# A change to a kernel

A Trainium2 kernel in raw Bass. Each change is traced through the code before it is run; then its result is given, and at the end why.

## The inputs

From the reference program:

~~~python
D_MODEL = 1024
BATCH = 1
SEQ = 1024
DEPTH = 1
N_MEM = 256
D_MIX = D_MODEL
D_A = D_MIX // 4
D_B = D_MIX // 4
D_C = D_MIX // 2
H_A = 4
H_B = 4
H_C = 4
DH_A = D_A // H_A
DH_B = D_B // H_B
DH_C = D_C // H_C
CHUNK = 128
CONV_B = 31
CONV_C = 4
CONV_F = 3
N_XHEADS = 4
DH_X = D_MODEL // N_XHEADS
D_FF = ((8 * D_MODEL // 3 + 255) // 256) * 256
D_IN = 2 * D_A + 2 * D_B + 2 * D_C + 2 * H_C
RMS_EPS = 1e-6
LN_EPS = 1e-5
CHUNK_2 = 64
D_MIX_2 = D_MODEL
SWA_HEAD_DIM = 64
SWA_HEADS = (D_MIX_2 // 2) // SWA_HEAD_DIM
SWA_KV_HEADS = 2
SWA_WIDTH = SWA_HEADS * SWA_HEAD_DIM
SWA_KV_WIDTH = SWA_KV_HEADS * SWA_HEAD_DIM
WINDOW = 128
WINDOW_CHUNKS = WINDOW // CHUNK_2
HGRN_HEAD_DIM = 128
HGRN_WIDTH = D_MIX_2 - SWA_WIDTH
HGRN_HEADS = HGRN_WIDTH // HGRN_HEAD_DIM
IN_SIZES = (SWA_WIDTH, SWA_KV_WIDTH, SWA_KV_WIDTH,
            HGRN_WIDTH, HGRN_WIDTH, HGRN_WIDTH, HGRN_WIDTH)
D_IN_2 = sum(IN_SIZES)
IN_SPLITS = [int(v) for v in np.cumsum(IN_SIZES)[:-1]]
def setup_inputs(seed=0):
    out = dict(first_inputs(seed))
    for name, value in second_inputs(seed + 1).items():
        if name != "x":
            out[name + "_2"] = value
    return out
def setup_inputs(seed=0):
    import zlib
    import numpy as np
    out = dict(_drawn_inputs(seed))
    spreads = {}
    factors = {'b_igate': 42.587,
     'ln_a_g': 8.0,
     'ln_a_b': 8.0,
     'conv_b_b': 2.668,
     'gn_b_g': 5.74,
     'gn_b_b': 4.96,
     'conv_c_b': 2.8,
     'hn_c_g': 5.831,
     'skip_c': 8.0,
     'norm_x_g': 8.0,
     'norm_mem_g': 8.0,
     'norm_ffn_g': 3.353,
     'conv_f_b': 4.245,
     'sinks_2': 64.0,
     'hgrn_lb_2': 6.256}
    for name, (base, spread) in spreads.items():
        noise = np.random.default_rng([zlib.crc32(name.encode()), seed]).standard_normal(out[name].shape)
        drawn = base * np.exp(spread * noise) if base else spread * noise
        out[name] = __import__('jax').numpy.asarray(drawn.astype(out[name].dtype))
    for name, factor in factors.items():
        out[name] = (out[name] * factor).astype(out[name].dtype)
    return out
~~~

## The kernel

This version passes the check below. Parts that the changes do not touch are left out, as marked.

~~~python
from contextlib import ExitStack
import numpy as np
import concourse.bass as bass
from concourse import mybir
F32 = mybir.dt.float32
F32R = mybir.dt.float32r
U32 = mybir.dt.uint32
ACT = mybir.ActivationFunctionType
ALU = mybir.AluOpType
AX = mybir.AxisListType.X
P = 128
T = 1024
D = 1024
KT = D // P
HALF = 512
CH = 128
NCH = T // CH
# ... lines 18 to 20 left out
NH = 4
# ... lines 22 to 29 left out
BLOCK0, PROD0 = {}, {}
# ... lines 31 to 62 left out
        self.eng, self.sem, self.n, self.turn = eng, sem, 0, 0
    def link(self, ins):
        ins.then_inc(self.sem, 1)
        self.n += 1
        self.eng.wait_ge(self.sem, self.turn + self.n)
    def enter(self, i, first, per):
        self.turn, self.start, self.per = (i - first) * per, self.n, per
    def leave(self, trips):
        assert self.n - self.start == self.per, self.n - self.start
        self.n, self.turn = self.start + trips * self.per, 0
def program(nc, ap):
    ctx = ExitStack()
    with ctx:
        semaphores = {}
        def s(name):
            if name not in semaphores:
                semaphores[name] = ctx.enter_context(nc.semaphore(name))
            return semaphores[name]
# ... lines 81 to 101 left out
        act_hi = place("act_hi", [P, KT, T], F32R)
        act_lo = place("act_lo", [P, KT, T], F32R)
# ... lines 104 to 106 left out
        W = place("work", [P, FT, T])
        TMP = place("tmp", [P, 4, T])
        rstd = place("rstd", [P, T])
        cst = place("cst", [P, NKEPT])
        phase = place("phase", [P, 512])
        cols = place("cols", [P, NCOLS])
        small = place("small", [P, 64])
        epsc = place("epsc", [P, 4])
# ... lines 115 to 120 left out
        hi_as_f32 = act_hi[:, :, :].bitcast(F32)
        lo_free = place("lo_free", [P, 4, T], over="act_lo", offset=4 * T)
        hi_free = place("hi_free", [P, 4, T], over="act_hi", offset=4 * T)
        G = ctx.enter_context(nc.psum_tensor("products", [P, 2, T], F32))
        N = ctx.enter_context(nc.psum_tensor("others", [P, 2, T], F32))
# ... lines 126 to 131 left out
        def col(name, k):
            return cols[:, COL[name] + k:COL[name] + k + 1]
        Wc = W[:, :, :].rearrange("p k (c t) -> p k c t", t=CH)
# ... lines 135 to 137 left out
        Tc = TMP[:, :, :].rearrange("p k (c t) -> p k c t", t=CH)
        flat = W[:, :, :].rearrange("p k t -> p (k t)")
        tflat = TMP[:, :, :].rearrange("p k t -> p (k t)")
        sq = [TMP[:, 0, :], TMP[:, 1, :]]
        ssum, root = TMP[:, 2, :], TMP[:, 3, :]
        ident, ones, blk = const("ident"), const("ones"), const("blk")
# ... lines 144 to 147 left out
        heads = lambda v: v.rearrange("p (h t) -> p h t", h=NH)
        xcs, xvs, qT, qw, kT, kw, Wt, Pm = (heads(ml(n)) for n in range(8))
        winter, emm, Et, dn = (heads(ml(8 + n)) for n in range(4))
        vt = ml(12, 2).rearrange("p (h t) -> p h t", h=NH)
        Cst = ml(14, 2).rearrange("p (h t) -> p h t", h=NH)
        sel = phase[:, :].rearrange("p (h t) -> p h t", h=NH)
# ... lines 154 to 157 left out
        Gf = G[:, :, :].rearrange("p a t -> p (a t)")
        Nf = N[:, :, :].rearrange("p a t -> p (a t)")
        Gb = [heads(Gf[:, 512 * n:512 * n + 512]) for n in range(4)]
        Nb = [heads(Nf[:, 512 * n:512 * n + 512]) for n in range(4)]
        z2_tile = [20, 21, 16, 17, 18, 19, 4, 5, 6, 7, 0, 1, 2, 3, 8, 9, 10, 11, 12, 13, 14, 15]
        z2_slots = [G[:, 0, :], G[:, 1, :], N[:, 1, :]] + [G[:, (n + 1) % 2, :] for n in range(3, 22)]
        sw_prob = [TMP[:, 0, :], TMP[:, 1, :]]
        sw_pT = TMP[:, 2, :]
# ... lines 166 to 183 stand in the diff
        std_slots = [N[:, 0, :], N[:, 1, :], G[:, 0, :], G[:, 1, :]]
        mix_jobs = [(ones, 256, [W[:, 10, :], W[:, 11, :]]), (blk, 64, [W[:, 2, :]]), (blk, 64, [W[:, 3, :]])]
        hn_jobs = [(ones, P, [W[:, 4 + n, :]]) for n in range(4)]
        gm_tokens = hi_free[:, 2:4, :].rearrange("p a t -> p (a t)")
        block = ctx.enter_context(nc.Block())
        @block.sync
        def _(sp):
# ... lines 191 to 210 left out
        def _(pool):
# ... lines 212 to 214 left out
            def split(b, turn, slot, low_only=False):
                if low_only:
                    pool.wait_ge(s("kv_high"), low_only(b) + 1)
                else:
                    pool.wait_ge(s(f"weights_loaded{slot}"), 16 * (turn + 1))
# ... lines 220 to 224 left out
                pool.tensor_tensor(w_lo[:, slot, :], w_raw[:, slot, :], w_hi[:, slot, :].bitcast(F32),
                                   ALU.subtract).then_inc(s("weights_split"), 1)
# ... lines 227 to 249 left out
            for k in range(KT):
                pool.wait_ge(s("px_y"), k + 1)
                pool.tensor_tensor(W[:, k, :], W[:, k, :], W[:, 8 + k, :], ALU.add).then_inc(s("px_h"), 1)
            split_blocks(BLOCK0["ffn2"] + 2, NBLOCKS)
            for k in range(1, KT, 2):
                pool.wait_ge(s("pf_y"), k + 1)
                pool.tensor_tensor(W[:, k, :], W[:, k, :], W[:, 8 + k, :], ALU.add).then_inc(s("pf_h_odd"), 1)
        @block.tensor
        def _(pe):
# ... lines 259 to 293 left out
            def gemm(name, n, ready, hi=act_hi, lo=act_lo, width=T, after_two=None, beside=None):
                b, p = BLOCK0[name], PROD0[name]
                peel = 2 + n % 2
                for j in range(peel):
                    project(b + j, p + j, (b + j) % 2, G[:, (p + j) % 2, :], hi, lo, width, ready if j == 0 else None,
                            beside if j == 0 else None)
                    if j == 1 and after_two:
                        after_two()
                with pe.Fori(peel, n, 2) as i:
                    for j in range(2):
                        project(i + (b + j), i + (p + j), (b + peel + j) % 2, G[:, (p + peel + j) % 2, :], hi, lo, width)
# ... lines 305 to 413 left out
            def memory_sums(x):
                def run():
                    pe.wait_ge(s(x + "_mem_sq"), 1)
                    for k in range(KT):
                        last = pe.matmul(N[:, 1, 0:MEM], ones, flat[:, 12 * T + k * MEM:12 * T + (k + 1) * MEM],
                                         start=(k == 0), stop=(k == KT - 1))
                    last.then_inc(s(x + "_mem_sums"), 1)
                return run
            def cross(x):
# ... lines 423 to 425 left out
                def scores(c, slot):
                    pe.wait_ge(s("xa_q_staged"), c + 1 + XA0[x])
                    for h in range(NH):
                        for k in range(2):
                            last = pe.matmul(score_slots[slot][:, MEM * h:MEM * (h + 1)], qs[slot][:, 2 * h + k, :],
                                             keys[:, 2 * h + k, :], start=(k == 0), stop=(k == 1))
                    last.then_inc(s("xa_scores"), 1)
# ... lines 433 to 488 left out
            def total(out, tile):
# ... lines 490 to 492 left out
                last.then_inc(s("fin_totals"), 1)
            def window_scores(u):
                i = u // 4
                pe.wait_ge(s("evacuated"), PROD0["z2"] + 3 + i)
# ... lines 497 to 510 left out
            def window_turn(u):
                pe.wait_ge(s("sw_probs"), u + 1)
                if u:
                    pe.wait_ge(s("sw_out"), u)
# ... lines 515 to 518 left out
                last.then_inc(s("sw_turned"), 1)
            def window_values(u):
# ... lines 521 to 530 left out
                last.then_inc(s("sw_pv"), 1)
            def turn_values():
                pe.wait_ge(s("evacuated"), PROD0["z2"] + 3)
                for c in range(NCH):
                    last = pe.transpose(sw_turn[:, c * CH:(c + 1) * CH], W[:, 21, c * CH:(c + 1) * CH], ident)
                last.then_inc(s("sw_v_turned"), 1)
            def z2():
                b, p = BLOCK0["z2"], PROD0["z2"]
                def beside(n):
                    def run(k):
                        if k == 1 and n == 3:
                            turn_values()
                        if k == 2 and n < 19:
                            window_scores(n - 3)
                        if k == 4 and 4 <= n < 20:
# ... lines 546 to 551 stand in the diff
                    project(b + n, p + n, (b + n) % 2, z2_slots[n], act_hi, act_lo, T, "z2" if n == 0 else None,
                            beside(n) if n >= 3 else None, free=free)
                    if n == 1:
                        pe.wait_ge(s("evacuated"), p)
                        pe.wait_ge(s("fin_sum"), KT)
                        total(N[:, 0, :], fin_sum)
                    if n == 2:
# ... lines 559 to 620 stand in the diff
                                          [(s("cb_done"), 2), (s("evacuated"), PROD0["out1"])]])
            gmlp()
            mlstm()
            pe.wait_ge(s("ml_kept"), NCH + 1)
            standardize("hn", hn_jobs, [[(s("ml_h"), NCH + 1)]] * 4)
            pe.wait_ge(s("std_root"), STD0["hn"][0] + 1)
            gemm("out1", 8, lambda k: (s("y1_lo"), max(4, k + 1)), after_two=memory_sums("1"))
            def attention(x):
                gemm("k" + x, 8, "m" + x, m_hi, m_lo, MEM)
                value_gemm("v" + x)
                gemm("q" + x, 8, "q" + x, after_two=norm_sums("q" + x))
                cross(x)
                pe.wait_ge(s("xa_o_lo"), NCH + 1 + XA0[x])
                gemm("xo" + x, 8, None)
            attention("1")
            ffn("ffn1")
            z2()
# ... lines 638 to 651 stand in the diff
            ffn("ffn2")
            norm_sums("pf")()
        @block.scalar
        def _(act):
            chain = Chain(act, s("act_chain"))
            def apart():
                act.wait_ge(s("consts"), 32)
            def squares(name, src, ready, before_last=None):
                for k in range(KT):
# ... lines 661 to 665 left out
                    act.activation(sq[k % 2], src(k), ACT.Square).then_inc(s("squares"), 1)
            def roots(name):
                act.wait_ge(*norm("token_sums", name, 1, 1))
                chain.link(act.activation(root, N[:, 0, :], ACT.Ln, bias=epsc[:, 0:1], scale=1.0 / D))
                act.activation(rstd[:, :], root, ACT.Exp, scale=-0.5).then_inc(s("roots"), 1)
            def weights_high(x, n):
# ... lines 672 to 674 left out
                act.activation(w_hi[:, b % 2, :], w_raw[:, b % 2, :], ACT.Copy).then_inc(s("kv_high"), 1)
            def split_high(name, src, gain, ready=None, beside=None):
                for k in range(KT):
# ... lines 678 to 681 left out
                    act.activation(act_hi[:, k, :], src(k), ACT.Identity, scale=col(gain, k)).then_inc(s("operand_hi"), 1)
            def standardize(name, jobs):
                job0, done = STD0[name]
                for t in range(sum(len(tiles) for _, _, tiles in jobs)):
                    act.wait_ge(s("std_centred"), done + t + 1)
                    tile = [tile for _, _, tiles in jobs for tile in tiles][t]
                    act.activation(hi_free[:, t, :], tile, ACT.Square).then_inc(s("std_sq"), 1)
# ... lines 689 to 691 left out
                for n in range(len(jobs)):
                    act.activation(lo_free[:, n, :], lo_free[:, n, :], ACT.Exp, scale=-0.5).then_inc(s("std_root"), 1)
# ... lines 694 to 707 left out
            for k in range(KT):
                act.wait_ge(s(f"x_in{k}"), 16)
                act.activation(act_hi[:, k, :], W[:, k, :], ACT.Identity, scale=col("mix1", k)).then_inc(s("operand_hi"), 1)
                if k >= 2:
                    act.wait_ge(*norm("squares_summed", "z1", k - 1))
                act.activation(sq[k % 2], W[:, k, :], ACT.Square).then_inc(s("squares"), 1)
# ... lines 714 to 719 left out
            act.activation(rowE[0:NH, :], rowE[0:NH, :], ACT.Ln, bias=1.0).then_inc(s("row_log"), 1)
            for n in range(2):
                act.wait_ge(s("evacuated"), E0 + 4 + n)
# ... lines 723 to 726 left out
            for n in range(4):
                act.wait_ge(s("evacuated"), E0 + 10 + n)
# ... lines 729 to 794 left out
            def cross(x):
# ... lines 796 to 808 left out
                def chunk(c, slot, ahead=3):
                    act.wait_ge(s("xa_turned"), c + 1 + XA0[x])
                    act.activation(pT, N[:, 1, :], ACT.Copy).then_inc(s("xa_pT"), 1)
# ... lines 812 to 819 left out
                act.wait_ge(s("evacuated"), PROD0["xo" + x])
# ... lines 821 to 829 left out
            def ffn(name, two_tile_function):
                def hidden(c):
# ... lines 832 to 840 left out
                    for j in range(2):
                        act.wait_ge(s("ff_hidden"), 2 * c + j + 1 + FF0[name])
                        act.activation(g_hi[:, j, :], W[:, 16 + j, :], ACT.Copy).then_inc(s("ff_g_hi"), 1)
# ... lines 844 to 864 left out
            for k in range(KT):
                act.wait_ge(s("evacuated"), PROD0["z2"] - KT + k + 1)
                act.activation(act_hi[:, k, :], W[:, k, :], ACT.Identity, scale=fold[:, k:k + 1]).then_inc(s("operand_hi"), 1)
                act.activation(fin_sq(k), W[:, k, :], ACT.Square).then_inc(s("fin_squares"), 1)
                load(ap["parked"][:, k, :], W[:, k, :], "parked")
            load(phase[:, :], ap["consts"][:, CST["hg_reset"]:CST["hg_reset"] + 512], "phase2_in")
            def window_exponentials(u):
                o = 20 * (u % 2)
                act.wait_ge(s("sw_negmax"), u + 1)
                for n in range(4):
                    act.activation(sw_prob[u % 2][:, n * 256:(n + 1) * 256], sw_prob[u % 2][:, n * 256:(n + 1) * 256], ACT.Exp,
                                   bias=small[:, o + 8 + n:o + 9 + n], accum_out=small[:, o + 12 + n:o + 13 + n])
                act.activation(small[:, o + 16:o + 20], small[:, o + 4:o + 8], ACT.Exp).then_inc(s("sw_exps"), 1)
            def turned_probs(u):
                act.wait_ge(s("sw_turned"), u + 1)
                if u:
                    act.wait_ge(s("sw_pv"), u)
                act.activation(sw_pT, sw_turn, ACT.Copy).then_inc(s("sw_pT"), 1)
            def window_out(u):
                act.wait_ge(s("sw_pv"), u + 1)
                at = slice((u % 4) * 256, (u % 4) * 256 + 256)
# ... lines 886 to 892 stand in the diff
            chain.link(act.activation(fin_root, N[:, 0, :], ACT.Ln, bias=epsc[:, 2:3], scale=1.0 / D))
            act.activation(z2_scale, fin_root, ACT.Exp, scale=-0.5).then_inc(s("fin_roots"), 1)
            act.wait_ge(s("lb_diff"), 1)
            act.activation(small[:, 48:52], small[:, 48:52], ACT.Exp).then_inc(s("lb_exp"), 1)
            act.wait_ge(s("fin_totals"), 2)
            act.wait_ge(s("fin_roots"), 1)
            chain.link(act.activation(fin_root, N[:, 0, :], ACT.Ln, bias=epsc[:, 0:1], scale=1.0 / D))
            act.activation(fin_root, fin_root, ACT.Exp, scale=-0.5).then_inc(s("fin_roots"), 1)
            act.wait_ge(s("fin_roots"), 2)
            load(parked_scale, fin_root, "scale_out")
# ... lines 903 to 970 stand in the diff
            def post(name, nxt, gain, src_done, before_last=None, beside=None):
                squares(name, y_tile, src_done, before_last)
                roots(name)
                for k in range(KT):
                    if beside:
                        beside(k)
                    act.wait_ge(s(name + "_h"), k + 1)
                    act.activation(act_hi[:, k, :], W[:, k, :], ACT.Identity, scale=col(gain, k)).then_inc(s("operand_hi"), 1)
                    if k >= 2:
                        act.wait_ge(*norm("squares_summed", nxt, k - 1))
                    act.activation(sq[k % 2], W[:, k, :], ACT.Square).then_inc(s("squares"), 1)
# ... lines 982 to 1001 left out
        def _(dve):
            chain = Chain(dve, s("dve_chain"))
# ... lines 1004 to 1009 left out
            def sums(name, k):
                dve.wait_ge(*norm("squares", name, k + 1))
                if k:
                    dve.wait_ge(*norm("squares_summed", name, k))
                    dve.tensor_tensor(ssum, ssum, sq[k % 2], ALU.add).then_inc(s("squares_summed"), 1)
# ... lines 1015 to 1018 left out
            def split_low(name, k, src, gain):
                dve.wait_ge(*operand_count("operand_hi", name, k + 1))
                dve.scalar_tensor_tensor(act_lo[:, k, :], src(k), col(gain, k), hi_as_f32[:, k, :], ALU.mult,
                                         ALU.subtract).then_inc(s("operand_lo"), 1)
            def low(name, k, tile, hi_count):
                dve.wait_ge(s(name + "_hi"), hi_count)
                dve.tensor_tensor(act_lo[:, k, :], tile, hi_as_f32[:, k, :], ALU.subtract).then_inc(s(name + "_lo"), 1)
# ... lines 1026 to 1045 left out
            dve.memset(epsc[:, 0:1], RMS_EPS).then_inc(s("eps"), 1)
            dve.memset(epsc[:, 1:2], LN_EPS).then_inc(s("eps"), 1)
# ... lines 1048 to 1272 left out
                        dve.tensor_tensor(TMP[:, j, :], ff_slots[j], rstd[:, :], ALU.mult).then_inc(s("evacuated"), 1)
# ... lines 1274 to 1300 left out
                        dve.tensor_tensor(target(o), target(o), ff_slots[o % 4], ALU.add).then_inc(s("evacuated"), 1)
# ... lines 1302 to 1314 left out
                    dve.tensor_tensor(target(o), target(o), ff_slots[o % 4], ALU.add).then_inc(s("evacuated"), 1)
# ... lines 1316 to 1357 left out
            def z2_low(k):
                dve.wait_ge(*operand_count("operand_hi", "z2", k + 1))
                dve.scalar_tensor_tensor(act_lo[:, k, :], W[:, k, :], fold[:, k:k + 1], hi_as_f32[:, k, :], ALU.mult,
                                         ALU.subtract).then_inc(s("operand_lo"), 1)
            dve.wait_ge(s("fold"), 4)
            for o in range(KT):
                dve.wait_ge(s("product_quarters"), 4 * (BLOCK0["z2"] - 2) + o + 1)
                dve.tensor_tensor(W[:, o, :], W[:, o, :], ff_slots[o % 4], ALU.add).then_inc(s("evacuated"), 1)
# ... lines 1366 to 1376 left out
            for k in range(1, KT):
                if k > 1:
                    dve.wait_ge(s("fin_sum1"), k - 1)
                dve.tensor_tensor(fin_sq(0), fin_sq(0), fin_sq(k), ALU.add).then_inc(s("fin_sum1"), 1)
# ... lines 1381 to 1387 left out
            def window_largest(u):
# ... lines 1389 to 1392 left out
                if u >= 2:
                    dve.wait_ge(s("sw_turned"), u - 1)
# ... lines 1395 to 1400 left out
                link(dve.scalar_tensor_tensor(split3(pr), split3(sw_score), 0.125,
                                              mask.rearrange("p (a m) -> p a m", a=1).to_broadcast(shape), ALU.mult, ALU.min))
                link(dve.tensor_reduce(of(0), pr.rearrange("p (j m) -> p j m", m=256), AX, ALU.max))
                link(dve.tensor_tensor(of(0), of(0), sinks, ALU.max))
                link(dve.tensor_tensor(of(4), sinks, of(0), ALU.subtract))
                dve.tensor_scalar(of(8), of(0), -1.0, None, ALU.mult).then_inc(s("sw_negmax"), 1)
            def window_probs(u):
                o = 20 * (u % 2)
                of = lambda n: small[:, o + n:o + n + 4]
                dve.wait_ge(s("sw_exps"), u + 1)
                link(dve.tensor_tensor(of(12), of(12), of(16), ALU.add))
                link(dve.reciprocal(of(12), of(12)))
                pr = sw_prob[u % 2].rearrange("p (j m) -> p j m", m=256)
                dve.tensor_tensor(pr, pr, of(12).rearrange("p (j m) -> p j m", m=1).to_broadcast([P, 4, 256]), ALU.mult)\
                   .then_inc(s("sw_probs"), 1)
            def z2_out(n):
# ... lines 1417 to 1428 stand in the diff
                z2_out(n)
            for n in range(3, 19):
# ... lines 1431 to 1463 stand in the diff
                q_, f_, o = Wc[:, 0:4, c, :], Wc[:, 4:8, c, :], c % 2
                dve.wait_ge(s("hg_exp"), 4 * c + 3)
                dve.scalar_tensor_tensor(hg_K2[o], f_, 1.0, hg_K2[o], ALU.subtract, ALU.mult, reverse0=True).then_inc(s("hg_k2"), 1)
                dve.scalar_tensor_tensor(hg_Q1[o], q_, qscale, hg_Q1[o], ALU.mult, ALU.mult).then_inc(s("hg_qk"), 1)
                dve.scalar_tensor_tensor(hg_K1[o], f_, 1.0, hg_K1[o], ALU.subtract, ALU.mult, reverse0=True).then_inc(s("hg_qk"), 1)
                dve.wait_ge(s("hg_exp"), 4 * c + 4)
                link(dve.tensor_copy(hg_decay(c), parts(hg_Q2[o])[:, :, 63:64]))
                dve.scalar_tensor_tensor(hg_Q2[o], q_, qscale, hg_Q2[o], ALU.mult, ALU.mult).then_inc(s("hg_qk"), 1)
            def masked(c):
                dve.wait_ge(s("hg_scores"), c + 1)
# ... lines 1474 to 1525 stand in the diff
            def post(name, nxt, post_gain, gain, loaded=None, beside=None):
                have_rstd(name)
                for k in range(KT):
                    if loaded:
                        dve.wait_ge(*loaded(k))
                    link(dve.scalar_tensor_tensor(root, W[:, 8 + k, :], col(post_gain, k), rstd[:, :], ALU.mult, ALU.mult))
                    dve.tensor_tensor(W[:, k, :], W[:, k, :], root, ALU.add).then_inc(s(name + "_h"), 1)
# ... lines 1533 to 1541 left out
            to_tiles("out2", "pm", y_tile, False, None, lambda: memory("2"), residual)
# ... lines 1543 to 1563 left out
            for k in range(KT):
                normalised("pf", k, "post_ffn")
                if k % 2 == 0:
                    dve.wait_ge(s("pf_y"), k + 1)
                    dve.tensor_tensor(W[:, k, :], W[:, k, :], W[:, 8 + k, :], ALU.add).then_inc(s("pf_h"), 1)
# ... lines 1569 to 1657 left out
~~~

## The check

Each version is built for the chip and then run in the instruction-level simulator with its race detector on. The run must end, and the outputs must be finite and agree with the reference within bounds. A version can fail by a data race, a semaphore race, a deadlock, NaN or inf, wrong values, a read of memory that it has not written, or a refusal by the build. The simulator fills memory that was never written with NaN and refuses most reads of bytes that still belong to an earlier tile. The race detector takes semaphore waits and drains, with what follows from them, as order. Queue order serves between TensorE's matmuls and transposes, except in the row-tile case below; on another engine it does not order a compute instruction's write after an earlier compute instruction's read, whatever the distance. It also counts as data races, when nothing orders them, two engines on one PSUM bank and 32-partition quadrant, reads included; two matmuls from different row tiles of one tiling mode into one bank and quadrant; and two Pool instructions in which different Q7 cores both read or both write the same 16 partitions, the cores being counted from each operand's start partition. A wait on an engine's compute instruction covers its earlier compute instructions. Most reads of SBUF or PSUM bytes last written under another tensor's name are refused, padding included.

## Change 1, to the kernel above

~~~diff
--- before.py
+++ after.py
@@ -166,18 +166,25 @@
         sw_score, sw_turn = N[:, 0, :], N[:, 1, :]
         def unit_chunks(u):
             return (1, 0) if u % 4 == 0 else (2 * (u % 4), 2 * (u % 4) + 1)
+        z2_dst = lambda n: TMP[:, (3, 0, 1, 2)[n - 18], :] if n >= 18 else W[:, z2_tile[n], :]
         hh = hi_free.rearrange("p k t -> p (k t)")
         late = W[:, 20:22, :].rearrange("p k t -> p (k t)")
         pair_of = lambda v, n: [heads(v[:, 512 * (n + o):512 * (n + o) + 512]) for o in range(2)]
-        hg_Q1, hg_K1, hg_K2, hg_Q2 = (pair_of(hh, 2 * n) for n in range(4))
+        hg_Q1, hg_K1, hg_K2, hg_Q2 = ([heads(late[:, 512 * n:512 * n + 512]), heads(hh[:, 512 * n:512 * n + 512])] for n in range(4))
         hg_vtok, hg_k2tok = pair_of(rstd[:, :], 0)
-        hg_D1, hg_S = pair_of(late, 0)
-        hg_AT = heads(late[:, 1024:1536])
-        hg_squared = lo_free.rearrange("p k (c t) -> p k c t", t=CH)
-        hg_out = [Gb[3], Nb[0]]
-        hg_b = lambda c: heads(tflat[:, 512 * c:512 * c + 512])
-        hg_b_of = lambda h: tflat.rearrange("p (c h t) -> p c h t", h=NH, t=CH)[:, :, h, :]
+        hg_D1, hg_S = pair_of(hh, 4)
+        hg_AT = heads(hh[:, 3072:3584])
+        hg_cums = W[:, 12:16, :].rearrange("p k t -> p (k t)")
+        hg_b = lambda c: heads(hg_cums[:, 512 * c:512 * c + 512])
+        hg_b_of = lambda h: hg_cums.rearrange("p (c h t) -> p c h t", h=NH, t=CH)[:, :, h, :]
+        hg_sums = hg_cums
+        hg_sum = lambda c: hg_sums[:, 512 * c:512 * c + 512]
+        hg_gate = lambda c, h: TMP[:, (3, 0, 1, 2)[h], c * CH:(c + 1) * CH]
+        hg_turn_v, hg_turn_k, hg_score, hg_out = Nb[0], Nb[1], Nb[2], [Nb[3], Gb[0]]
+        hg_new = [Gb[2], Gb[3]]
+        hg_norm = Gf[:, 512:1024]
         hg_decay = lambda c: small[:, 8 * (c % 3):8 * (c % 3) + 8].rearrange("p (h t) -> p h t", t=1)
+        hg_batches = [(0, 4), (4, 6), (6, 8)]
         parked_scale = nc.dram_tensor("parked_scale", (P, T), F32, kind="Internal").ap()
         fin_sq = lambda k: W[:, 8 + k, :]
         z2_scale, fin_sum, fin_root = rstd[:, :], TMP[:, 3, :], TMP[:, 3, :]
@@ -546,6 +553,9 @@
                             window_turn(n - 4)
                         if k == 6 and 4 <= n < 20:
                             window_values(n - 4)
+                        if k == 4 and n == 21:
+                            hgrn_turn(0)
+                            hgrn_scores(0)
                     return run
                 for n in range(22):
                     free = p - 3 + n if n < 3 else p + n - 2 if n < 5 else p + n - 1
@@ -559,62 +569,69 @@
                         pe.wait_ge(s("fin_roots"), 1)
                         pe.wait_ge(s("fin_sum1"), KT - 1)
                         total(N[:, 0, :], fin_sq(0))
+            def hgrn_turn(c):
+                pe.wait_ge(s("hg_k2"), c + 1)
+                if c:
+                    pe.wait_ge(s("hg_tokens"), 2 * c)
+                else:
+                    pe.wait_ge(s("sw_out"), 16)
+                for h in range(NH):
+                    pe.transpose(hg_turn_v[:, h, :], Wc[:, 8 + h, c, :], ident)
+                for h in range(NH):
+                    last = pe.transpose(hg_turn_k[:, h, :], hg_K2[c % 2][:, h, :], ident)
+                last.then_inc(s("hg_turned"), 1)
+            def hgrn_scores(c):
+                pe.wait_ge(s("hg_qk"), 3 * c + 2)
+                if c:
+                    pe.wait_ge(s("hg_masked"), c)
+                for h in range(NH):
+                    last = pe.matmul(hg_score[:, h, :], hg_K1[c % 2][:, h, :], hg_Q1[c % 2][:, h, :], start=True, stop=True)
+                last.then_inc(s("hg_scores"), 1)
             def mixer2():
-                pe.wait_ge(s("evacuated"), PROD0["out2"])
-                pe.wait_ge(s("hg_init"), 2)
-                def turn(c):
-                    pe.wait_ge(s("hg_k2"), c + 1)
-                    if c:
-                        pe.wait_ge(s("hg_tokens"), 2 * c)
-                    for h in range(NH):
-                        pe.transpose(Gb[1][:, h, :], Wc[:, 8 + h, c, :], ident)
-                    for h in range(NH):
-                        last = pe.transpose(Gb[2][:, h, :], hg_K2[c % 2][:, h, :], ident)
-                    last.then_inc(s("hg_turned"), 1)
-                def scores(c):
-                    pe.wait_ge(s("hg_qk"), 3 * c + 2)
-                    if c:
-                        pe.wait_ge(s("hg_masked"), c)
-                    for h in range(NH):
-                        last = pe.matmul(Gb[0][:, h, :], hg_K1[c % 2][:, h, :], hg_Q1[c % 2][:, h, :], start=True, stop=True)
-                    last.then_inc(s("hg_scores"), 1)
-                def intra(c):
-                    pe.wait_ge(s("hg_masked"), c + 1)
+                def updates(c):
                     pe.wait_ge(s("hg_tokens"), 2 * c + 2)
-                    if c >= 2:
-                        pe.wait_ge(s("hg_gated"), c - 1)
-                        pe.wait_ge(s("hg_squares"), c - 1)
-                    for h in range(NH):
-                        last = pe.matmul(hg_out[c % 2][:, h, :], hg_vtok[:, h, :], hg_AT[:, h, :], start=(h == 0), stop=False,
-                                         skip_group_check=True)
-                    last.then_inc(s("hg_intra"), 1)
-                def updates(c):
                     if c:
                         pe.wait_ge(s("hg_S"), 2 * c)
                     for h in range(NH):
                         for sub in range(2 if c + 1 < NCH else 1):
                             r = slice(64 * sub, 64 * sub + 64)
-                            last = pe.matmul(Nb[2 + sub][:, h, :], hg_k2tok[r, h, :], hg_vtok[r, h, :], start=True, stop=True)
+                            last = pe.matmul(hg_new[sub][:, h, :], hg_k2tok[r, h, :], hg_vtok[r, h, :], start=True, stop=True)
                     last.then_inc(s("hg_update"), 1)
                 def inter(c, sub):
                     pe.wait_ge(s("hg_qk"), 3 * c + 3)
-                    if c or sub:
-                        pe.wait_ge(s("hg_S"), 2 * c + sub)
+                    pe.wait_ge(s("hg_S"), 2 * c + sub)
                     r = slice(64 * sub, 64 * sub + 64)
                     for h in range(NH):
-                        last = pe.matmul(hg_out[c % 2][:, h, r], hg_S[:, h, :], hg_Q2[c % 2][:, h, r], start=False,
-                                         stop=(sub == 1 and h == 3), skip_group_check=True)
+                        last = pe.matmul(hg_out[c % 2][:, h, r], hg_S[:, h, :], hg_Q2[c % 2][:, h, r],
+                                         start=(sub == 0 and h == 0), stop=(sub == 1 and h == 3), skip_group_check=True)
                     last.then_inc(s("hg_inter"), 1)
-                turn(0)
-                scores(0)
+                def intra(c):
+                    pe.wait_ge(s("hg_masked"), c + 1)
+                    pe.wait_ge(s("hg_tokens"), 2 * c + 2)
+                    for h in range(NH):
+                        last = pe.matmul(hg_out[c % 2][:, h, :], hg_vtok[:, h, :], hg_AT[:, h, :], start=(c == 0 and h == 0),
+                                         stop=False, skip_group_check=True)
+                    last.then_inc(s("hg_intra"), 1)
+                def square_sums(c):
+                    pe.wait_ge(s("hg_squares"), c + 1)
+                    if c:
+                        pe.wait_ge(s("hg_summed"), c)
+                    pe.matmul(hg_norm, ones, hg_sum(c), start=True, stop=True).then_inc(s("hr_sums"), 1)
+                pe.wait_ge(s("evacuated"), PROD0["out2"])
                 for c in range(NCH):
+                    if c:
+                        if c >= 2:
+                            pe.wait_ge(s("hg_gated"), c - 1)
+                        inter(c, 0)
+                    updates(c)
                     intra(c)
-                    updates(c)
-                    inter(c, 0)
+                    inter(c, 1)
                     if c + 1 < NCH:
-                        turn(c + 1)
-                        scores(c + 1)
-                    inter(c, 1)
+                        hgrn_turn(c + 1)
+                        hgrn_scores(c + 1)
+                    if c:
+                        square_sums(c - 1)
+                square_sums(NCH - 1)
             pe.wait_ge(s("consts"), 32)
             gemm("z1", 17, "z1", beside=lambda k: square_sum("z1", k))
             standardize("mix", mix_jobs, [[(s("gelus"), 4)], [(s("cb_done"), 1)],
@@ -638,14 +655,8 @@
             mixer2()
             pe.wait_ge(s("sw_o_lo"), 4)
             pe.wait_ge(s("hg_gated"), NCH)
-            pe.wait_ge(s("hg_squares"), NCH)
-            for n in range(4):
-                for h in range(2):
-                    c = slice(h * HALF, (h + 1) * HALF)
-                    last = pe.matmul(std_slots[n][:, c], ones, lo_free[:, n, c], start=True, stop=True)
-                last.then_inc(s("hr_sums"), 1)
-            pe.wait_ge(s("hr_root"), 1)
-            gemm("out2", 8, lambda k: (s("y2_lo"), max(1, k - 3)), after_two=memory_sums("2"))
+            gemm("out2", 8, lambda k: (s("y2_lo"), max(0, k - 3) * len(hg_batches)) if k > 3 else (s("sw_o_lo"), 4),
+                 after_two=memory_sums("2"))
             norm_sums("pm")()
             attention("2")
             norm_sums("px")()
@@ -886,7 +897,7 @@
                 act.activation(W[:, 16 + u // 4, at], sw_turn[:, 0:256], ACT.Copy).then_inc(s("sw_out"), 1)
             def z2_function(n):
                 if n >= 0 and z2_tile[n] // 4 in (0, 1, 3):
-                    tile = W[:, z2_tile[n], :]
+                    tile = z2_dst(n)
                     act.wait_ge(s("evacuated"), PROD0["z2"] + n + 1)
                     act.activation(tile, tile, ACT.Sigmoid if z2_tile[n] // 4 == 1 else ACT.Silu).then_inc(s("z2_act"), 1)
             act.wait_ge(s("fin_totals"), 1)
@@ -903,68 +914,93 @@
             act.wait_ge(s("sw_v_turned"), 1)
             act.activation(W[:, 21, :], sw_turn, ACT.Copy).then_inc(s("sw_v"), 1)
             window_exponentials(0)
+            def logs(h):
+                act.wait_ge(s("hg_f"), h + 1)
+                act.activation(hg_b_of(h), W[:, 4 + h, :].rearrange("p (c t) -> p c t", t=CH), ACT.Ln).then_inc(s("hg_log"), 1)
             for n in range(4, 20):
                 z2_function(n - 1 if n > 6 else -1)
+                if n == 12:
+                    act.wait_ge(s("fin_totals"), 2)
+                    for h in range(NH):
+                        logs(h)
                 turned_probs(n - 4)
                 if n < 19:
                     window_exponentials(n - 3)
                 window_out(n - 4)
             z2_function(19)
-            act.wait_ge(s("hg_f"), 4)
-            act.wait_ge(s("scale_out"), 16)
-            for h in range(NH):
-                act.activation(hg_b_of(h), W[:, 4 + h, :].rearrange("p (c t) -> p c t", t=CH), ACT.Ln).then_inc(s("hg_log"), 1)
-            z2_function(20)
-            z2_function(21)
-            act.wait_ge(s("evacuated"), PROD0["out2"])
             def exponentials(c):
                 act.wait_ge(s("hg_d"), 2 * c + 1)
                 if c >= 2:
                     act.wait_ge(s("hg_scores"), c - 1)
-                act.activation(hg_Q1[c % 2], hg_D1, ACT.Exp).then_inc(s("hg_exp"), 1)
-                act.activation(hg_K1[c % 2], hg_D1, ACT.Exp, scale=-1.0).then_inc(s("hg_exp"), 1)
+                act.activation(hg_K1[c % 2], hg_D1 if c else hg_Q1[0], ACT.Exp, scale=-1.0).then_inc(s("hg_exp"), 1)
+                act.activation(hg_Q1[c % 2], hg_D1 if c else hg_Q1[0], ACT.Exp).then_inc(s("hg_exp"), 1)
                 act.wait_ge(s("hg_d"), 2 * c + 2)
                 act.activation(hg_K2[c % 2], hg_K2[c % 2], ACT.Exp).then_inc(s("hg_exp"), 1)
                 if c >= 2:
-                    act.wait_ge(s("hg_inter"), 2 * c - 2)
+                    act.wait_ge(s("hg_inter"), 2 * c - 3)
                 act.activation(hg_Q2[c % 2], hg_b(c), ACT.Exp).then_inc(s("hg_exp"), 1)
             def tokens(c):
                 act.wait_ge(s("hg_turned"), c + 1)
                 if c:
                     act.wait_ge(s("hg_update"), c)
-                act.activation(hg_vtok, Gb[1], ACT.Copy).then_inc(s("hg_tokens"), 1)
-                act.activation(hg_k2tok, Gb[2], ACT.Copy).then_inc(s("hg_tokens"), 1)
+                    act.wait_ge(s("hg_intra"), c)
+                else:
+                    act.wait_ge(s("evacuated"), PROD0["out2"])
+                act.activation(hg_vtok, hg_turn_v, ACT.Copy).then_inc(s("hg_tokens"), 1)
+                act.activation(hg_k2tok, hg_turn_k, ACT.Copy).then_inc(s("hg_tokens"), 1)
             def squared(c):
-                act.wait_ge(s("hg_inter"), 2 * c + 2)
-                act.activation(hg_squared[:, :, c, :], hg_out[c % 2], ACT.Square).then_inc(s("hg_squares"), 1)
+                act.wait_ge(s("hg_inter"), 2 * c + 1)
+                act.activation(heads(hg_sum(c)), hg_out[c % 2], ACT.Square).then_inc(s("hg_squares"), 1)
+            def summed(c):
+                act.wait_ge(s("hr_sums"), c + 1)
+                act.activation(hg_sum(c), hg_norm, ACT.Copy).then_inc(s("hg_summed"), 1)
+            def head_roots(n):
+                a, b = hg_batches[n]
+                act.wait_ge(s("hg_summed"), b)
+                part = hg_sums[:, 512 * a:512 * b]
+                chain.link(act.activation(part, part, ACT.Ln, bias=epsc[:, 0:1], scale=1.0 / P))
+                act.activation(part, part, ACT.Exp, scale=-0.5).then_inc(s("hr_root"), 1)
+            def recurrent_high(n):
+                a, b = hg_batches[n]
+                t = slice(a * CH, b * CH)
+                act.wait_ge(s("hr_y"), b)
+                for h in range(NH):
+                    act.activation(act_hi[:, 4 + h, t], W[:, h, t], ACT.Copy).then_inc(s("y2_hi"), 1)
             def attention_high(n):
                 act.activation(act_hi[:, n, :], W[:, 16 + n, :], ACT.Copy).then_inc(s("sw_o_hi"), 1)
             exponentials(0)
+            z2_function(20)
+            z2_function(21)
+            act.wait_ge(s("evacuated"), PROD0["out2"])
+            tokens(0)
             exponentials(1)
-            tokens(0)
             for c in range(NCH):
                 if c:
                     squared(c - 1)
                 if c + 1 < NCH:
                     tokens(c + 1)
-                if c % 2 == 0:
-                    attention_high(c // 2)
                 if c + 2 < NCH:
                     exponentials(c + 2)
+                if c >= 2:
+                    summed(c - 2)
+                if 1 <= c <= 4:
+                    attention_high(c - 1)
+                if c == 5:
+                    head_roots(0)
+                if c == 7:
+                    head_roots(1)
+                    recurrent_high(0)
             squared(NCH - 1)
+            summed(NCH - 2)
+            summed(NCH - 1)
+            head_roots(2)
+            act.wait_ge(s("sw_o_hi"), 4)
+            act.wait_ge(s("hg_inter"), 2 * NCH - 1)
+            act.wait_ge(s("hg_S"), 2 * NCH - 1)
             load(W[:, 20:22, :], ap["memT2"], "2_mem_in")
-            for n in range(4):
-                act.wait_ge(s("hr_sums"), n + 1)
-                chain.link(act.activation(W[:, 16 + n, :], std_slots[n], ACT.Ln, bias=epsc[:, 0:1], scale=1.0 / P))
-            def hgrn_root(n):
-                act.activation(W[:, 16 + n, :], W[:, 16 + n, :], ACT.Exp, scale=-0.5).then_inc(s("hr_root"), 1)
-            hgrn_root(0)
-            for n in range(4):
-                if n < 3:
-                    hgrn_root(n + 1)
-                act.wait_ge(s("hr_y"), n + 1)
-                act.activation(act_hi[:, 4 + n, :], W[:, n, :], ACT.Copy).then_inc(s("y2_hi"), 1)
-            act.wait_ge(s("y2_lo"), 4)
+            recurrent_high(1)
+            recurrent_high(2)
+            act.wait_ge(s("y2_lo"), 4 * len(hg_batches))
             load(rstd[:, :], parked_scale, "scale_in")
             for k in range(KT):
                 load(W[:, k, :], ap["parked"][:, k, :], f"x_in{k}")
@@ -1417,12 +1453,17 @@
                 product("z2", n)
                 if z2_tile[n] == 0:
                     dve.wait_ge(s("parked"), 16 * KT)
-                dve.tensor_tensor(W[:, z2_tile[n], :], z2_slots[n], z2_scale, ALU.mult).then_inc(s("evacuated"), 1)
+                dve.tensor_tensor(z2_dst(n), z2_slots[n], z2_scale, ALU.mult).then_inc(s("evacuated"), 1)
             def forget(n):
                 h = z2_tile[n] - 4
                 dve.wait_ge(s("z2_act"), h + 1)
                 dve.tensor_scalar(W[:, 4 + h, :], W[:, 4 + h, :], small[:, 52 + h:53 + h], small[:, 48 + h:49 + h],
                                   ALU.mult, ALU.add).then_inc(s("hg_f"), 1)
+            def cumulated(c):
+                dve.wait_ge(s("hg_log"), NH)
+                dve.wait_ge(s("phase2_in"), 16)
+                part = hg_cums[:, 512 * c:512 * c + 512]
+                dve.tensor_tensor_scan(part, phase[:, :], part, 0.0, ALU.mult, ALU.add).then_inc(s("hg_b"), 1)
             dve.wait_ge(s("fin_roots"), 1)
             dve.wait_ge(s("parked"), 16 * KT)
             for n in range(3):
@@ -1431,33 +1472,28 @@
                 window_largest(n - 3)
                 if 4 <= z2_tile[n - 1] < 8:
                     forget(n - 1)
+                if n in (13, 14, 15, 16):
+                    cumulated(2 * (n - 13))
+                    cumulated(2 * (n - 13) + 1)
                 window_probs(n - 3)
+                if n == 18:
+                    dve.wait_ge(s("scale_out"), 16)
                 z2_out(n)
+            dve.wait_ge(s("sw_turned"), 15)
             z2_out(19)
-            z2_out(20)
-            dve.wait_ge(s("hg_log"), NH)
-            dve.wait_ge(s("phase2_in"), 16)
-            for c in range(NCH):
-                part = tflat[:, 512 * c:512 * c + 512]
-                dve.tensor_tensor_scan(part, phase[:, :], part, 0.0, ALU.mult, ALU.add).then_inc(s("hg_b"), 1)
-            z2_out(21)
+            dve.wait_ge(s("sw_pv"), 16)
             qscale = float(P) ** -0.5
-            dve.wait_ge(s("evacuated"), PROD0["out2"])
-            dve.wait_ge(s("sw_out"), 16)
-            dve.memset(hg_AT, 0.0).then_inc(s("hg_init"), 1)
-            dve.memset(hg_S, 0.0).then_inc(s("hg_init"), 1)
-            dve.wait_ge(s("hg_init"), 2)
-            dve.wait_ge(s("hg_b"), 8)
-            dve.wait_ge(s("phase2_in"), 16)
             hmask = const("hg_mask").bitcast(U32).rearrange("p (a t) -> p a t", a=1).to_broadcast([P, NH, P])
             parts = lambda v: v.rearrange("p h (a t) -> p (h a) t", t=64)
             def decays(c):
-                if c:
+                if c == 0:
+                    dve.wait_ge(s("hg_b"), 8)
+                if c >= 2:
                     dve.wait_ge(s("hg_exp"), 4 * c - 2)
-                if c >= 2:
                     dve.wait_ge(s("hg_turned"), c - 1)
                 b_ = parts(hg_b(c))
-                dve.tensor_tensor(parts(hg_D1), b_, b_[:, :, 31:32].to_broadcast([P, 8, 64]), ALU.subtract).then_inc(s("hg_d"), 1)
+                dve.tensor_tensor(parts(hg_D1 if c else hg_Q1[0]), b_, b_[:, :, 31:32].to_broadcast([P, 8, 64]), ALU.subtract)\
+                   .then_inc(s("hg_d"), 1)
                 dve.tensor_tensor(parts(hg_K2[c % 2]), b_[:, :, 63:64].to_broadcast([P, 8, 64]), b_, ALU.subtract)\
                    .then_inc(s("hg_d"), 1)
             def weighted(c):
@@ -1474,52 +1510,74 @@
                 if c:
                     dve.wait_ge(s("hg_intra"), c)
                 dve.memset(small[:, 60:61], 0.0)
-                dve.copy_predicated(hg_AT, hmask, Gb[0]).then_inc(s("hg_masked"), 1)
+                dve.copy_predicated(hg_AT, hmask, hg_score).then_inc(s("hg_masked"), 1)
             def state(c, sub):
                 dve.wait_ge(s("hg_update"), c + 1)
-                dve.wait_ge(s("hg_inter"), 2 * c + sub + 1)
                 if c or sub:
+                    dve.wait_ge(s("hg_inter"), 2 * c + sub)
                     dve.wait_ge(s("hg_S"), 2 * c + sub)
+                if c == 0 and sub == 0:
+                    dve.tensor_copy(hg_S, hg_new[0]).then_inc(s("hg_S"), 1)
+                    return
                 for h in range(NH):
                     last = dve.scalar_tensor_tensor(hg_S[:, h, :], hg_S[:, h, :], hg_decay(c)[:, 2 * h + sub, :],
-                                                    Nb[2 + sub][:, h, :], ALU.mult, ALU.add)
+                                                    hg_new[sub][:, h, :], ALU.mult, ALU.add)
                 last.then_inc(s("hg_S"), 1)
             def gated(c):
                 dve.wait_ge(s("hg_squares"), c + 1)
-                dve.wait_ge(s("z2_act"), 12)
-                dve.scalar_tensor_tensor(Wc[:, 0:4, c, :], hg_out[c % 2], col("onorm", 0), Wc[:, 12:16, c, :], ALU.mult, ALU.mult)\
-                   .then_inc(s("hg_gated"), 1)
+                if c == 0:
+                    dve.wait_ge(s("z2_act"), 12)
+                for a, b in ((0, 1), (1, 4)):
+                    last = dve.scalar_tensor_tensor(Wc[:, a:b, c, :], hg_out[c % 2][:, a:b, :], col("onorm", 0),
+                                                    Tc[:, (a + 3) % 4:(a + 3) % 4 + b - a, c, :], ALU.mult, ALU.mult)
+                last.then_inc(s("hg_gated"), 1)
+            def normed(n):
+                a, b = hg_batches[n]
+                dve.wait_ge(s("hr_root"), n + 1)
+                dve.wait_ge(s("hg_gated"), b)
+                for c in range(a, b):
+                    dve.tensor_tensor(Wc[:, 0:4, c, :], Wc[:, 0:4, c, :], heads(hg_sum(c)), ALU.mult).then_inc(s("hr_y"), 1)
+            def recurrent_low(n):
+                a, b = hg_batches[n]
+                t = slice(a * CH, b * CH)
+                for h in range(NH):
+                    dve.wait_ge(s("y2_hi"), NH * n + h + 1)
+                    dve.tensor_tensor(act_lo[:, 4 + h, t], W[:, h, t], hi_as_f32[:, 4 + h, t], ALU.subtract).then_inc(s("y2_lo"), 1)
             def attention_low(n):
                 dve.wait_ge(s("sw_o_hi"), n + 1)
                 dve.tensor_tensor(act_lo[:, n, :], W[:, 16 + n, :], hi_as_f32[:, n, :], ALU.subtract).then_inc(s("sw_o_lo"), 1)
             decays(0)
+            z2_out(20)
+            weighted(0)
+            z2_out(21)
+            dve.memset(hg_AT, 0.0).then_inc(s("hg_init"), 1)
+            dve.wait_ge(s("hg_init"), 1)
+            masked(0)
             decays(1)
-            weighted(0)
-            weighted(1)
-            masked(0)
             for c in range(NCH):
                 state(c, 0)
+                if c == 0:
+                    weighted(1)
+                if c + 2 < NCH:
+                    decays(c + 2)
+                if c + 1 < NCH:
+                    state(c, 1)
+                if c:
+                    gated(c - 1)
                 if c + 1 < NCH:
                     masked(c + 1)
                 if c + 2 < NCH:
-                    decays(c + 2)
-                if c:
-                    gated(c - 1)
-                if c + 1 < NCH:
-                    state(c, 1)
-                if c % 2:
-                    attention_low(c // 2)
-                if c + 2 < NCH:
                     weighted(c + 2)
+                if 2 <= c <= 5:
+                    attention_low(c - 2)
+                if c == 6:
+                    normed(0)
             gated(NCH - 1)
-            dve.wait_ge(s("hg_gated"), NCH)
-            for n in range(4):
-                dve.wait_ge(s("hr_root"), n + 1)
-                dve.tensor_tensor(W[:, n, :], W[:, n, :], W[:, 16 + n, :], ALU.mult).then_inc(s("hr_y"), 1)
-                if n:
-                    low("y2", 3 + n, W[:, n - 1, :], n)
-            dve.wait_ge(s("hr_y"), 4)
-            low("y2", 7, W[:, 3, :], 4)
+            normed(1)
+            recurrent_low(0)
+            normed(2)
+            recurrent_low(1)
+            recurrent_low(2)
             def normalised(name, k, gain):
                 dve.scalar_tensor_tensor(W[:, 8 + k, :], W[:, 8 + k, :], col(gain, k), rstd[:, :], ALU.mult, ALU.mult)\
                    .then_inc(s(name + "_y"), 1)
~~~

### Trace

1. Hunks in order.
 - Aliases: `z2_dst` sends z2 tiles 12..15 to TMP[3,0,1,2]. The c-even halves of Q1/K1/K2/Q2 go to `late` (W[20:22]) and the c-odd halves to `hh[0:2048]`. `hg_D1`, `hg_S`, `hg_AT` go to `hh[2048:2560]`, `[2560:3072]`, `[3072:3584]`. `hg_cums`/`hg_sums` use W[12:16]. PSUM: turns Nb0/Nb1, scores Nb2, out Nb3/Gb0, updates Gb2/Gb3, norm Gb1.
 - PE z2: first turn and scores at n=21, k=4.
 - PE mixer2: the order becomes inter(c,0), updates, intra, inter(c,1), then the next turn/scores, then `square_sums(c-1)`.
 - out2: its ready rule counts `y2_lo` in batches.
 - ACT: `z2_dst`; logs at n=12; changed waits; `summed`, `head_roots`, `recurrent_high`.
 - DVE: `z2_dst`; `cumulated` at n=13..16; changed waits; `normed`, `recurrent_low`; a new loop order.

2. `late` reuse. W[20] and W[21] hold the window keys and values. DVE runs `dve.wait_ge(s("sw_pv"), 16)` before `decays(0)` writes `hg_Q1[0]` and `hg_K2[0]`. The sixteenth value product follows all score products on the PE queue, and the Trainium skill's tensor page states that matmuls complete in program order. Closed by that wait.

3. `z2_dst`. n=18 writes TMP3, which is `fin_root`; `if n == 18: dve.wait_ge(s("scale_out"), 16)` covers its DMA read. n=19 writes TMP0, which is `sw_prob[0]`, last turned at u=14; `sw_turned` 15 covers it. n=20 and 21 write TMP1 and TMP2 after `sw_pv` 16. All four are ordered.

4. Could the logs overwrite live squares in W[12:16]? `fin_sq(4..7)` lies there; ACT waits `fin_totals` 2, after the sum of squares is consumed. `forget` reaches 4 at DVE n=10 (tile index 9), before ACT's n=12 needs `hg_f` 4. DVE n=13 then needs `hg_log` 4, which ACT issues before `turned_probs(8)`; that depends on DVE n=11. There is no cycle.

5. Early first chunk. ACT `exponentials(0)` needs `hg_d` 1 and 2, issued before `z2_out(20)`. K1[0] is made from Q1[0] first, then Q1[0] in place; DVE `weighted(0)` waits `hg_exp` 3 and 4. PE at n=21, k=4 waits `hg_k2` 1 and `hg_qk` 2; these follow `z2_out(20)`, which needs only product 20, already complete. `hgrn_turn(0)` writes Nb0/Nb1 and `hgrn_scores(0)` writes Nb2 after `sw_out` 16, while G takes the projection. No stall and no shared bank shows.

6. Accumulation and row tiles. For c=0, `intra` opens with start and `inter(0,1)` adds. For c≥1, `inter(c,0)` starts at h=0 only, and the later columns find cleared bits and overwrite; `intra` then adds. That is one start per bank, as the skill's PSUM page asks. `updates` puts rows 0:64 into Gb2 and rows 64:128 into Gb3, different banks. `inter(c,0)` waits `hg_gated` c-1, so the bank of chunk c-2 has been read.

7. Semaphore arithmetic. `hg_inter` is 1 after chunk 0, then 2c and 2c+1. `squared(c)` waits 2c+1: right. `state(c,0)` waits 2c (first half read) and `state(c,1)` waits 2c+1. `hg_S` reaches 15 after `state(7,0)`; PE `inter(7,1)` waits 2*7+1=15. `exponentials(c)` waits 2c-3, the end of chunk c-2. The counts agree.

8. `recurrent_high(n)` writes `act_hi[:, 4 + h, t]`. `hi_free` is `over="act_hi", offset=4 * T`, that is tiles 4..7 (the earlier code wrote act_hi[0..3] while `hi_free` was live). So tile 4+h, column x, is `hh[1024*h + x]`. Batch 0 has t = 0:512 and writes:
 - h=0: hh[0:512] = `hg_Q1[1]`
 - h=1: hh[1024:1536] = `hg_K2[1]`
 - h=2: hh[2048:2560] = `hg_D1`
 - h=3: hh[3072:3584] = `hg_AT`
 It is issued by ACT at c=7, before chunk 7 is finished. Are all four dead?

9. The only wait inside it is `act.wait_ge(s("hr_y"), b)` with b=4, raised by `normed(0)` at DVE c=6. Before that in DVE c=6 stand state(6,0), state(6,1), gated(5) and `masked(7)`. `masked(7)` waits `hg_scores` 8, so scores(7) and turn(7) are done: `hg_Q1[1]` and `hg_K2[1]` are dead. `weighted(7)`, at DVE c=5, waited `hg_exp` 32, so ACT's own reads of `hg_D1` are complete. Three of the four close.

10. `hg_AT`: `masked(7)` writes it with chunk 7's scores, and PE `intra(7)` reads it after `hg_masked` 8. What tells ACT that `intra(7)` has ended? `masked(7)` waits `hg_intra` 7, which covers only `intra(6)`. ACT's waits by c=7:
 - `squared(6)`: `hg_inter` 13, raised by inter(6,1), before `intra(7)`.
 - `tokens(7)`, at c=6: `hg_intra` 7.
 - `summed(5)`: `hr_sums` 6, raised by `square_sums(5)` at the end of PE c=6.
 - `head_roots(1)`: `hg_summed` 6.
 - `recurrent_high(0)`: `hr_y` 4.
 Every one is satisfiable before `intra(7)` issues. DVE's `normed(0)` needs `hr_root` 1 and `hg_gated` 4, also earlier. The next wait implying chunk 7's products, `act.wait_ge(s("hg_inter"), 2 * NCH - 1)`, stands after the loop, ahead of `recurrent_high(1)` only.

11. Hence ACT's h=3 copy into act_hi[:,7,0:512] and PE's four `hg_AT` reads in `intra(7)` have no order between them. Both follow `masked(7)`, on separate paths. In time the copy comes after four DVE multiplies and three ACT copies, so `intra(7)` may often have finished; the detector goes by waits, not by time. Were the copy to land first, chunk 7 would also read bytes last written under act_hi's name.

12. Remaining places. `recurrent_high(1)` and `(2)` overwrite K1[1], Q2[1] and `hg_S`; the post-loop waits on `hg_inter` 15 and `hg_S` 15 cover them. The memT2 load into W[20:22] follows the same waits, with c=6's `late` uses older. `y2_lo` totals 12; k=4 waits 3, but the batch-major count makes 3 mean three heads of batch 0, so a gemm start at `y2_lo` 3 would be early. The ordering of `memory_sums` and the left-out `project` lines does not settle it, though: `max(0, k-3)*3` gives 3, 6, 9, 12 for k=4..7, and tile 4's batch-2 part is the ninth increment. If `project` waits per k just before reading tile k, PE could read act_lo[4] before its last batch is written: a second unordered pair, resting on how `project` applies `ready`, which is left out.

13. Ranking: no build refusal or stall is found. The `hg_AT` overwrite follows from printed lines on every schedule, as an absent order, and comes before out2's possible early read. Both are unordered accesses to SBUF. The forecast is a data race, first between `recurrent_high(0)` at h=3 and `intra(7)`.

Verdict before the run: it fails with a data race (chance of passing: 7 in 100).

### Result

The version failed with a data race.

~~~text
RaceCondition: Single-core race (core 0)
WRITE(act_hi_49) without proper synchronization with prior op READ(hi_free_69) which is PE instruction #7871, but this WRITE is only synchronized with PE instructions through #7862.
Prior Instruction I-4599 :  PE Matmult wait:S[hg_tokens]>=16 out=[dt.float32@products_set:[[2048, 128], [1, 128]]] in=[dt.float32@hi_free_69_set+3072:[[4096, 128], [1, 128]], dt.float32@rstd_56_set:[[1024, 128], [1, 128]]] start_tensor_calc=False stop_tensor_calc=False tile_size=(128, 128) tile_position=(0, 0) 
Current Instruction I-7325 : ACT Activation out=[dt.float32r@act_hi_49_set+7168:[[8192, 128], [1, 512]]] in=[dt.float32@work_54_set+3072:[[22528, 128], [1, 512]], 0, 1, 0] func=ActivationFunctionType.Copy  update:S[y2_hi]++1
~~~

## Trying a fix

Steps 10 and 11 name this pair: PE's `hg_AT` read at `hi_free`+3072 in `intra(7)` (tokens 16), and ACT's copy at `act_hi`+7168, h=3 of `recurrent_high(0)`. ACT lacks `hg_intra` 8. Mended too: step 12's early `y2_lo` counts. A wait on `hg_summed` also guards `hg_norm` reuse by out2, in case it is not ordered already.

~~~diff
--- before.py
+++ after.py
@@ -656,5 +656,6 @@
             pe.wait_ge(s("sw_o_lo"), 4)
             pe.wait_ge(s("hg_gated"), NCH)
-            gemm("out2", 8, lambda k: (s("y2_lo"), max(0, k - 3) * len(hg_batches)) if k > 3 else (s("sw_o_lo"), 4),
+            pe.wait_ge(s("hg_summed"), NCH)
+            gemm("out2", 8, lambda k: (s("y2_lo"), NH * (len(hg_batches) - 1) + k - 3) if k > 3 else (s("sw_o_lo"), 4),
                  after_two=memory_sums("2"))
             norm_sums("pm")()
@@ -990,4 +991,5 @@
                 if c == 7:
                     head_roots(1)
+                    act.wait_ge(s("hg_intra"), NCH)
                     recurrent_high(0)
             squared(NCH - 1)
~~~

`hg_intra` 8 follows all four `hg_AT` reads. `intra(7)` and `inter(7,0)` before it need `hg_masked` 8, tokens 16, `hg_qk` 24, `hg_S` 14 and `hg_gated` 6, none behind this ACT wait. Tiles 4 to 7 now wait for `y2_lo` 9, 10, 11 and 12, their last batches. `hg_summed` 8 needs only the last square sum, already queued before it. No wait cycle shows; a hidden fault in left-out lines is the remaining risk. Chance of passing: 85 in 100.

The patched version passed the check.

The pass confirms that `hg_intra` 8 closes the reported race; the patched version was not run on a chip. It cures the fault, though heads 0 to 2 now wait too; a wait before h=3 would do. The `hg_norm` hunk guesses at the left-out `PROD0`, the count hunk at `project`; neither was tested alone. "needs only the last square sum" is false: ACT must first pass `hg_intra` 8 and `hr_y` 4.

## Why change 1 failed

The rule is the check's: semaphore waits or drains, with what follows from them, must order two engines' accesses to the same bytes when at least one is a write. The Trainium skill's big-picture page calls unsynchronised access to one memory a real hazard, so a chip could read overwritten masked scores, depending on timing (not run). In the kernel before the change, `hg_AT` lay in `late`, and `act_hi` tiles 4 to 7 were written after `hr_sums`.

The trace in hindsight. The forecast was right. Steps 8 to 10 decided it; their offsets and wait values recount correctly, and the message confirms the pair named in step 11.

Two side claims are false. Step 10 calls the explicit `hg_inter` wait after the loop the next one to imply chunk 7's products, but `squared(NCH - 1)` waits for the same 15 before it; that too comes after `recurrent_high(0)`, so the race stands. The other is in step 6: for c≥1 "`intra` then adds". `inter(c, 0)` writes only columns 0:64 of each head, so `intra` adds there and overwrites 64:128, whose bits are clear. The sums are still right.

Step 12's second fault rests partly on the left-out `project`. Its counts hold: waits of 3, 6, 9, 12, while tiles 4 to 7 are complete at 9, 10, 11, 12. The patched version waits for exactly 9 to 12, but no run shows whether the old counts raced.

To carry over. When a change writes the final operand in batches inside a loop whose scratch overlays that operand, map each batch's columns onto every scratch alias. For each, find the wait that covers its last use, the final trip included.
